# A change to a kernel

A Trainium2 kernel in Tile. Each change is traced through the code before it is run; then its result is given, and at the end why.

## The inputs

From the reference program:

~~~python
D_MODEL = 1024
BATCH = 1
SEQ = 256
DEPTH = 1
HEAD_DIM = 64
ROT_DIM = HEAD_DIM // 4
ROPE_THETA = 500000.0
QBLK = 128
DA_HEADS = 4
DA_V_DIM = 2 * HEAD_DIM
DA_QK_W = DA_HEADS * 2 * HEAD_DIM
DA_V_W = DA_HEADS * DA_V_DIM
DIL_PAIRS = ((128, 1), (512, 4), (2048, 16))
DIL_GROUPS = len(DIL_PAIRS)
DIL_HEADS = 8
DIL_W = DIL_HEADS * HEAD_DIM
IN_COLS = 2 * DA_QK_W + DA_V_W + 3 * DIL_GROUPS * DIL_W + 2 * D_MODEL
N_EXPERTS = 32
TOP_K = 4
D_FF = D_MODEL
SWIGLU_ALPHA = 1.702
SWIGLU_LIMIT = 7.0
MOE_BLK = 128
DN_ALPHA = (2 * DEPTH) ** 0.25
DN_BETA = (8 * DEPTH) ** -0.25
EPS = 1e-5
kernel_name = "hybrid_diffattn_dilated_moe_deepnorm"
_drawn_inputs = setup_inputs
def setup_inputs(seed: int = 0) -> dict:
    key = jax.random.key(seed)
    ks = jax.random.split(key, 24)
    f32 = jnp.float32
    L = DEPTH
    def nrm(k, shape, scale):
        return jax.random.normal(k, shape, f32) * scale
    return {
        "x": nrm(ks[0], (BATCH, SEQ, D_MODEL), 1.0),
        "w_in": nrm(ks[1], (L, D_MODEL, IN_COLS), D_MODEL ** -0.5),
        "b_gate": nrm(ks[2], (L, 2 * D_MODEL), 0.02),
        "lam_q1": nrm(ks[3], (L, HEAD_DIM), 0.1),
        "lam_k1": nrm(ks[4], (L, HEAD_DIM), 0.1),
        "lam_q2": nrm(ks[5], (L, HEAD_DIM), 0.1),
        "lam_k2": nrm(ks[6], (L, HEAD_DIM), 0.1),
        "subln_g": 1.0 + nrm(ks[7], (L, DA_V_DIM), 0.02),
        "w_oa": nrm(ks[8], (L, DA_V_W, D_MODEL), DA_V_W ** -0.5),
        "w_ob": nrm(ks[9], (L, DIL_W, D_MODEL), DIL_W ** -0.5),
        "w_o": nrm(ks[10], (L, D_MODEL, D_MODEL), DN_BETA * D_MODEL ** -0.5),
        "ln1_g": 1.0 + nrm(ks[11], (L, D_MODEL), 0.02),
        "ln1_b": nrm(ks[12], (L, D_MODEL), 0.02),
        "w_router": nrm(ks[13], (L, D_MODEL, N_EXPERTS), D_MODEL ** -0.5),
        "b_router": nrm(ks[14], (L, N_EXPERTS), 0.01),
        "w_gu": nrm(ks[15], (L, N_EXPERTS, D_MODEL, 2 * D_FF), D_MODEL ** -0.5),
        "b_gu": nrm(ks[16], (L, N_EXPERTS, 2 * D_FF), 0.02),
        "w_down": nrm(ks[17], (L, N_EXPERTS, D_FF, D_MODEL), DN_BETA * D_FF ** -0.5),
        "b_down": nrm(ks[18], (L, N_EXPERTS, D_MODEL), 0.02),
        "ln2_g": 1.0 + nrm(ks[19], (L, D_MODEL), 0.02),
        "ln2_b": nrm(ks[20], (L, D_MODEL), 0.02),
    }
def setup_inputs(seed=0):
    import zlib
    import numpy as np
    out = dict(_drawn_inputs(seed))
    spreads = {}
    factors = {'b_gate': 7.744,
     'lam_q1': 4.492,
     'lam_k1': 3.65,
     'lam_q2': 8.0,
     'subln_g': 5.358,
     'b_router': 4.492,
     'b_gu': 8.0,
     'b_down': 6.44,
     'ln2_g': 2.835,
     'ln2_b': 2.949}
    for name, (base, spread) in spreads.items():
        noise = np.random.default_rng([zlib.crc32(name.encode()), seed]).standard_normal(out[name].shape)
        drawn = base * np.exp(spread * noise) if base else spread * noise
        out[name] = __import__('jax').numpy.asarray(drawn.astype(out[name].dtype))
    for name, factor in factors.items():
        out[name] = (out[name] * factor).astype(out[name].dtype)
    return out
~~~

## The kernel

This version passes the check below. Parts that the changes do not touch are left out, as marked.

~~~python
from contextlib import ExitStack
import concourse.bass as bass
import concourse.tile as tile
from concourse import mybir
from concourse._compat import with_exitstack
F32 = mybir.dt.float32
F32R = mybir.dt.float32r
BF = mybir.dt.bfloat16
I32 = mybir.dt.int32
U32 = mybir.dt.uint32
AF = mybir.ActivationFunctionType
OP = mybir.AluOpType
AX = mybir.AxisListType
PSUM = bass.MemoryType.PSUM
T = 256
D = 1024
NE = 32
ALPHA = 2.0 ** 0.25
EPS = 1e-5
# ... lines 20 to 23 left out
NST = 2
C_ID, C_TRI, C_IO0, C_IO1 = 0, 128, 256, 384
# ... lines 26 to 33 stand in the diff
    nc = tc.nc
    def bcast(ap):
        return bass.AP(tensor=ap.tensor, offset=ap.offset, ap=[[0, 128]] + [list(a) for a in ap.ap])
# ... lines 37 to 43 stand in the diff
        nc.sync.dma_start(xt[:, k:k + 2], x_t[:, k:k + 2])
        nc.sync.dma_start(w0[:, k * 512:k * 512 + 1024], wmix[0, :, k * 512:k * 512 + 1024])
    cst = cp.tile([128, NCONST], F32)
    nc.sync.dma_start(cst, consts)
    ident = cst[:, C_ID:C_ID + 128]
    mhalf = cst[:, C_NH:C_NH + 1]
    x1 = xp.tile([128, 2, D], F32)
    def wchunk(i):
        if i == 0:
            return w0
        w = ringa.tile([128, 4096], F32, tag="slot", name="w")
        nc.sync.dma_start(w, wmix[i])
        return w
    tri = cp.tile([128, 128], BF)
    nc.vector.tensor_copy(tri, cst[:, C_TRI:C_TRI + 128])
    ones = cp.tile([128, 128], BF)
    nc.vector.memset(ones, 1.0)
# ... lines 61 to 76 stand in the diff
        nc.scalar.copy(h, src)
        nc.vector.tensor_tensor(l, src, h.bitcast(F32), op=OP.subtract)
    for k in range(8):
        split(xh[:, k], xl[:, k], xt[:, k])
    lsum = cp.tile([128, 4], F32)
    scr = sc.tile([128, 64], F32, tag="ya", name="scr")
    pending = []
    def product(ah, al, w, kk, n, outs):
        def go(k0, first, last):
            wv = w.rearrange("p (k n) -> p k n", k=kk)
            for k in range(kk):
                if k == kk * 3 // 4:
                    while pending:
# ... lines 90 to 92 left out
                    h = ws.tile([128, 512], F32R, tag="wh", name="wh")
                    l = ws.tile([128, 512], F32R, tag="wl", name="wl")
# ... lines 95 to 103 left out
    def proj(i):
        acc = [ps1.tile([128, 512], F32, tag="acc", name="acc", bufs=4) for _ in range(2)]
# ... lines 106 to 108 left out
    def proj_qk(i):
        acc = proj(i)
# ... lines 111 to 127 left out
                p = ps1.tile([128, 4, 128], F32, tag="tp", name="tp", bufs=2)
# ... lines 129 to 133 left out
    def proj_v(i):
        acc = proj(i)
# ... lines 136 to 144 left out
    nc.sync.dma_start(lamt.rearrange("p a d -> p (a d)"), bcast(lam))
    nc.sync.dma_start(slg, bcast(subln))
    va = proj_v(2)
    for j in range(2):
        nc.vector.tensor_tensor_reduce(scr, lamt[:, 2 * j], lamt[:, 2 * j + 1], scale=1.0, scalar=0.0,
                                       op0=OP.mult, op1=OP.add, accum_out=lsum[:, j:j + 1])
    nc.scalar.activation(lsum[:, 0:2], lsum[:, 0:2], AF.Exp)
    nc.vector.tensor_scalar(lsum[:, 2:3], lsum[:, 0:1], lsum[:, 1:2], LAMBDA_INIT, op0=OP.subtract, op1=OP.add)
# ... lines 153 to 160 stand in the diff
        for c in range(2):
            s = ps1.tile([128, 2, T], F32, tag="s", name="s", bufs=2)
            rs = slice(c * 64, c * 64 + 64)
            for t in range(2):
                nc.tensor.matmul(s[:, t], qa[rs, h, t * 128:t * 128 + 128], ka[rs, h, :], start=True, stop=True)
            for t in range(2):
                i = 2 * c + t
                nc.vector.tensor_tensor_reduce(e[:, c, t], s[:, t], msk[:, t, 0:256], scale=1.0, scalar=-3e38,
                                               op0=OP.add, op1=OP.max, accum_out=st[:, i:i + 1])
        nc.vector.tensor_scalar(st[:, 4:8], st[:, 0:4], -0.125, None, op0=OP.mult)
# ... lines 171 to 178 left out
        p = ps1.tile([128, 2, 2, 128], F32, tag="tp", name="tp", bufs=2)
# ... lines 180 to 194 left out
        nc.vector.tensor_scalar(sq[:, 2:4], sq[:, 0:2], 1.0 / 128, EPS, op0=OP.mult, op1=OP.add)
        nc.gpsimd.tensor_tensor(sq[:, 4:6], sq[:, 2:4], mhalf.to_broadcast([128, 2]), op=OP.pow)
        p2 = ps1.tile([128, 2, 128], F32, tag="tp", name="tp", bufs=2)
        for t in range(2):
            nc.vector.scalar_tensor_tensor(ya[:, t], o[:, t], sq[:, 4 + t:5 + t], slg, op0=OP.mult, op1=OP.mult)
            nc.tensor.transpose(p2[:, t], ya[:, t], ident)
        split(yah[:, h], yal[:, h], p2.rearrange("p a b -> p (a b)"))
    qg, kg, vg = [], [], []
    for g in range(3):
# ... lines 204 to 211 stand in the diff
            ts = slice(t * 128, t * 128 + 128)
            ss = [ps1.tile([128, 512], F32, tag="s", name="s", bufs=2) for _ in range(2)]
            for g, cs, ks in ((0, slice(0, 256), slice(0, 256)), (1, slice(256, 384), ts), (2, slice(384, 512), ts)):
                for j in range(2):
                    rs = slice(j * 64, j * 64 + 64)
                    nc.tensor.matmul(ss[j][:, cs], qg[g][rs, c, ts], kg[g][rs, c, ks], start=True, stop=True)
            eT = []
            for j in range(2):
                e = sc.tile([128, 512], F32, tag="e", name="ed", bufs=2)
                st = sc.tile([128, 4], F32, tag="std", name="std", bufs=3)
                nc.vector.tensor_tensor_reduce(e, ss[j], msk[:, t, 256:768], scale=1.0, scalar=-3e38,
                                               op0=OP.add, op1=OP.max, accum_out=st[:, 0:1])
                nc.vector.tensor_scalar(st[:, 1:2], st[:, 0:1], -0.125, None, op0=OP.mult)
                nc.scalar.activation(e, e, AF.Exp, bias=st[:, 1:2], scale=0.125, accum_out=st[:, 2:3])
                nc.vector.reciprocal(st[:, 3:4], st[:, 2:3])
                nc.vector.tensor_scalar(e, e, st[:, 3:4], None, op0=OP.mult)
                p = ps1.tile([128, 4, 128], F32, tag="tp", name="tp", bufs=2)
                for k in range(4):
                    nc.tensor.transpose(p[:, k], e[:, k * 128:k * 128 + 128], ident)
                eT.append(sc.tile([128, 4, 128], F32, tag="pT", name="eT"))
                nc.scalar.copy(eT[j], p)
            for k in range(4):
                v = (vg[0][:, 0], vg[0][:, 1], vg[1][:, t], vg[2][:, t])[k]
                for j in range(2):
# ... lines 236 to 258 stand in the diff
        for k in ks:
            for c in cs:
                h, l = alloc(k, c)
                split(h, l, wv[:, k, c * 512:c * 512 + 512])
                out[k, c] = (h, l)
        return out
    def three(o, ah, al, hl, k, t, first, last):
        ts = slice(t * 128, t * 128 + 128)
        nc.tensor.matmul(o, ah[:, k, ts], hl[0], start=first, stop=False)
        nc.tensor.matmul(o, ah[:, k, ts], hl[1], start=False, stop=False)
        nc.tensor.matmul(o, al[:, k, ts], hl[0], start=False, stop=last)
    def fresh(k, c):
        h = ws.tile([128, 512], F32R, tag="wh", name="wh")
        l = ws.tile([128, 512], F32R, tag="wl", name="wl")
        return h, l
    def accs():
        return [[ps1.tile([128, 512], F32, tag="acc", name="acc", bufs=4) for _ in range(2)] for _ in range(2)]
# ... lines 276 to 283 stand in the diff
            for k in range(4):
                hl = pieces(w, [k], [c], fresh)[k, c]
                for t in range(2):
                    three(acc[t][c], yh, yl, hl, k, t, k == 0, k == 3)
            for t in range(2):
                g = gates[:, t, 2 * b + c]
                nc.vector.scalar_tensor_tensor(g, g, 1.0, acc[t][c], op0=OP.add, op1=OP.mult)
                if b == 1:
                    nc.vector.tensor_tensor(g, g, gates[:, t, c], op=OP.add)
                    p = ps1.tile([128, 4, 128], F32, tag="tp", name="tp", bufs=2)
                    for k in range(4):
                        nc.tensor.transpose(p[:, k], g[:, k * 128:k * 128 + 128], ident)
                    h = mh[:, 4 * c:4 * c + 4, t * 128:t * 128 + 128]
# ... lines 297 to 446 stand in the diff
        e = bass.ds(nc.sync.value_load(idx, min_val=0, max_val=NE - 1), 1)
        return [w[e].rearrange("o p f -> (o p) f") for w in EW]
    def fetch(w, s, n, parts=1):
        for i in range(parts):
            sl = slice(i * n // parts, (i + 1) * n // parts)
            nc.sync.dma_start(w[:, sl], s[:, sl])
    filled = [0]
    def fill():
        i = filled[0]
        filled[0] += 1
        if i >= len(ITEMS):
            return
        if ITEMS[i] == "norm":
            norm_table(i)
            return
        j, c = ITEMS[i]
        if c == 0:
            src[j] = sources(j, order[0:1, j:j + 1] if j >= NST else None)
        n = 4112 if c == 0 else 4096
# ... lines 466 to 490 stand in the diff
                nc.tensor.transpose(p[:, t], og[:, t], ident)
            nc.scalar.copy(ogT, p)
# ... lines 493 to 499 stand in the diff
                for t in range(2):
                    nc.tensor.matmul(p[:, i, 0:n], x1[:, t, (k + i) * 128:(k + i) * 128 + 128], oh[:, t, 0:n],
                                     start=t == 0, stop=t == 1)
# ... lines 503 to 509 stand in the diff
        return bias
    def expert_in(ws_, xg, b, n, act, done):
        g = psg.tile([128, 512], F32, tag="gu", name="gu")
# ... lines 513 to 519 stand in the diff
            if done and k % 4 == 3:
                done()
# ... lines 522 to 537 stand in the diff
            nc.vector.scalar_tensor_tensor(act[:, 4 * n:4 * n + 4], h[:, :, 1], 1.0, sg, op0=OP.add, op1=OP.mult)
        later(2, flip)
    def expert_out(ws_, act, ogT, done):
        d = psg.tile([128, 512], F32, tag="gu", name="dn")
# ... lines 542 to 545 left out
                                 start=k == 0, stop=k == 7)
        for k in range(8):
# ... lines 548 to 554 stand in the diff
                                  for n in range(2)])
    y = psy.tile([128, 2, 2, 512], F32)
    touched = set()
    def add_to_y(lhs, rhs, t, n):
        nc.tensor.matmul(y[:, t, n], lhs, rhs, start=(t, n) not in touched, stop=False, skip_group_check=True)
        touched.add((t, n))
    def cols(a, k, j):
        return [a[:, k + t, j:j + 1] for t in range(2)]
    def io(b):
        return cst[:, C_IO0 + 128 * b:C_IO0 + 128 * b + 128]
    key = cp.tile([128, NE], F32)
    col = cp.tile([NE, 4], F32)
# ... lines 567 to 592 left out
    def sort_b():
# ... lines 594 to 598 left out
    def gates_of_four():
# ... lines 600 to 603 left out
        for t in range(2):
            nc.vector.tensor_scalar(gw[:, t], gw[:, t], gs[:, 4 + t:5 + t], None, op0=OP.mult)
            nc.vector.tensor_tensor(eq[:, t], eq[:, t], gw[:, t][:, :, None].to_broadcast([128, 4, NE]), op=OP.mult)
            nc.vector.tensor_reduce(rg[:, 2 + t], eq[:, t].rearrange("p j e -> p e j"), axis=AX.X, op=OP.add)
    def sort_c():
        p = psm.tile([NE, 4, 128], F32, tag="m", name="prt")
        for j in range(4):
            nc.tensor.transpose(p[:, j], rg[:, j], ident)
        nc.vector.tensor_copy(rgT, p)
    def sort_d():
        p = psm.tile([128, 4, NE], F32, tag="m", name="prs")
        for j in range(4):
# ... lines 616 to 626 stand in the diff
        for m in range(1, 4):
            nc.gpsimd.tensor_scalar(ov[:, 2], ov[:, 0], 64.0 * m, None, op0=OP.is_gt)
            nc.gpsimd.tensor_tensor(ov[:, 1], ov[:, 1], ov[:, 2], op=OP.add)
        nc.gpsimd.memset(cums, 0.0)
        nc.gpsimd.tensor_copy(cums[:, 0, 1:], ov[:, 1])
        for m in range(5):
            s = 1 << m
            a, b = cums[:, m % 2], cums[:, (m + 1) % 2]
            nc.gpsimd.tensor_copy(b[:, 1:1 + s], a[:, 1:1 + s])
# ... lines 636 to 679 stand in the diff
                later(2, lambda t=t, n=n: (add_to_y(rgT[:, 2 + t], bdn[:, n * 512:n * 512 + 512], t, n),
# ... lines 681 to 697 stand in the diff
                residual()
            if n == 1 and j + 1 < NE:
                prepare(j + 1)
        for b in range(nb):
            w6 = [chunks.get((j, c)) for c in range(6)]
            expert_out(w6, acts[b], ogTs[b], fill if b == nb - 1 else None)
    drain()
    lnt = chunks["norm"]
# ... lines 706 to 714 stand in the diff
            nc.vector.tensor_scalar(sel[:, 1], cum[:, 0:NE], cnt, -64.0, op0=OP.subtract, op1=OP.mult)
            nc.vector.tensor_tensor(sel[:, 1], sel[:, 1], cap, op=OP.add)
            for i, row in enumerate([oc[:, 0], sel[:, 1], rgs[:, 0], rgs[:, 1], rgs[:, 2], rgs[:, 3]]):
                nc.vector.tensor_tensor_reduce(sel[:, 2], sel[:, 0], row, scale=1.0, scalar=0.0, op0=OP.mult,
                                               op1=OP.add, accum_out=val[:, i:i + 1])
            nc.vector.tensor_copy(ei, val[:, 0:1])
            for t in range(2):
                nc.vector.tensor_scalar(val[:, 2 + t:3 + t], val[:, 2 + t:3 + t], val[:, 1:2], None, op0=OP.subtract)
            sr = sources(NE, ei[0:1, 0:1])
# ... lines 724 to 739 stand in the diff
            expert_out(w6, act, ogT, None)
            drain()
            nc.vector.tensor_scalar(cnt, cnt, 1.0, None, op0=OP.add)
    for t in range(2):
        stt = cp.tile([128, 2, 6], F32, tag="bns", name="bns", bufs=2)
        mv = cp.tile([128, 4], F32, tag="mv", name="mv", bufs=2)
        for c in range(2):
            nc.vector.bn_stats(stt[:, c], y[:, t, c])
        norm_end(stt, mv)
        hs = [x1[:, t, c * 512:c * 512 + 512] for c in range(2)]
        gb = [(lnt[:, c * 512:c * 512 + 512], lnt[:, D + c * 512:D + c * 512 + 512]) for c in range(2)]
# ... lines 751 to 768 left out
def _layout(inputs):
# ... lines 770 to 789 left out
    bias = inputs["b_gu"][0].reshape(NE, 2, 8, 128).transpose(0, 3, 2, 1).reshape(NE, 128, 16)
# ... lines 791 to 793 left out
    dn = inputs["w_down"][0].reshape(NE, 2, 4, 128, D).transpose(1, 0, 3, 2, 4).reshape(2, NE, 128, 4096)
# ... lines 795 to 802 left out
    c[:, C_IOE:C_IOE + NE] = p[:NE]
# ... lines 804 to 806 left out
    for t in range(2):
        c[:, C_CC + 16 * t:C_CC + 16 * t + 16] = np.concatenate([cos[t], cos[t]], axis=1)
        c[:, C_SS + 16 * t:C_SS + 16 * t + 16] = np.concatenate([-sin[t], sin[t]], axis=1)
    e = np.arange(NE)
    key = (31 - e) + np.where(e < NST, 65536.0 * (NST - e), 0.0)
    c[:, C_KEY:C_KEY + NE] = key
    c[:NE, C_KEYC] = key
# ... lines 814 to 819 stand in the diff
    m = np.full((2, 128, 768), NEG, np.float32)
    q = order.reshape(2, 128, 1)
    k = order.reshape(1, 1, T)
    m[:, :, 0:256][k <= q] = 0.0
    m[:, :, 256:512][(k <= q) & (q - k <= 128)] = 0.0
    ks = order.reshape(2, 1, 128)
    m[:, :, 512:640][(ks <= q) & ((q - ks) % 4 == 0)] = 0.0
    m[:, :, 640:768][(ks <= q) & ((q - ks) % 16 == 0)] = 0.0
    a["masks"] = m.transpose(1, 0, 2)
    return a, order
_ARGS = ["x_tok", "x_t", "wmix", "b_gate", "lam", "subln", "ln", "lnc", "w_r", "b_r", "wg0", "wg1", "wg2", "wg3", "wd0",
         "wd1", "b_down", "consts", "masks"]
def kernel(**inputs):
# ... lines 833 to 838 left out
    for name in _ARGS:
        a = np.ascontiguousarray(laid[name])
        arrays[f"in_{name}_dram"] = a
        args.append(nc.dram_tensor(f"in_{name}_dram", a.shape, mybir.dt.from_np(a.dtype), kind="ExternalInput").ap())
    args.append(nc.dram_tensor("out_0_dram", (2, 128, D), F32, kind="ExternalOutput").ap())
# ... lines 844 to 850 left out
~~~

## The check

Each version is built for the chip and then run in the instruction-level simulator with its race detector on. The run must end, and the outputs must be finite and agree with the reference within bounds. A version can fail by a data race, a semaphore race, a deadlock, NaN or inf, wrong values, a read of memory that it has not written, or a refusal by the build. The simulator fills memory that was never written with NaN and refuses most reads of bytes that still belong to an earlier tile. Tile gives a tile its slot at its first write; tiles of one tag take their slots in the order in which the code first writes them, while other ready work may be reordered; a deadlock over slots is found when the kernel is built.

## Change 1, to the kernel above

~~~diff
--- before.py
+++ after.py
@@ -26,8 +26,8 @@
 C_CC, C_SS = 512, 544
 C_KEY, C_POS, C_CAP = 576, 608, 640
 C_KEYC, C_ECOL = 672, 673
-C_NH, C_IOE, C_FOLD = 674, 675, 707
-NCONST = 739
+C_NH, C_IOE, C_FOLD, C_ONE = 674, 675, 707, 739
+NCONST = 740
 @with_exitstack
 def layer(ctx: ExitStack, tc: tile.TileContext, x_tok, x_t, wmix, b_gate, lam, subln, ln, lnc, w_r, b_r,
           wg0, wg1, wg2, wg3, wd0, wd1, b_down, consts, masks, out):
@@ -37,7 +37,7 @@
     cp = ctx.enter_context(tc.tile_pool(name="cp", bufs=1, side="left"))
     ringa = ctx.enter_context(tc.tile_pool(name="ringa", bufs=3, side="left"))
     xp = ctx.enter_context(tc.tile_pool(name="xp", bufs=1, side="right"))
-    wk0 = ctx.enter_context(tc.tile_pool(name="wk0", bufs=1, side="right"))
+    gp = ctx.enter_context(tc.tile_pool(name="gp", bufs=1, side="right"))
     xt = ringa.tile([128, 8, T], F32, tag="slot", name="xt")
     w0 = ringa.tile([128, 4096], F32, tag="slot", name="w")
     for k in range(0, 8, 2):
@@ -61,16 +61,17 @@
     mix = ExitStack()
     att = ExitStack()
     mp = mix.enter_context(tc.tile_pool(name="mp", bufs=1, side="right"))
-    ws = mix.enter_context(tc.tile_pool(name="ws", bufs=3, side="right"))
+    ws = mix.enter_context(tc.tile_pool(name="ws", bufs=4, side="right"))
     ap = att.enter_context(tc.tile_pool(name="ap", bufs=1, side="left"))
     sc = att.enter_context(tc.tile_pool(name="sc", bufs=2, side="left"))
     ps1s = ExitStack()
     ps1 = ps1s.enter_context(tc.tile_pool(name="ps1", bufs=1, space=PSUM))
     msk = ap.tile([128, 2, 768], F32)
-    bc = mp.tile([128, 2, D], F32, tag="bc", name="bgate")
-    wr = mp.tile([128, 8, NE], F32, tag="wr", name="wr")
+    wr = mp.tile([128, 8, NE], F32, name="wr")
     brow = mp.tile([128, NE], F32, name="brow")
+    csr = mp.tile([128, NE], F32, name="csr")
     wrg = mp.tile([128, 8, NE], F32, name="wrg")
+    bc = mp.tile([128, D], F32, tag="bc", name="bgate")
     xh = mp.tile([128, 8, T], F32R, tag="ah", name="xh")
     xl = mp.tile([128, 8, T], F32R, tag="al", name="xl")
     def split(h, l, src):
@@ -153,8 +154,11 @@
     neglam = lsum[:, 3:4]
     nc.vector.tensor_scalar(neglam, lsum[:, 2:3], -1.0, None, op0=OP.mult)
     nc.vector.tensor_scalar(slg, slg, 1.0 - LAMBDA_INIT, None, op0=OP.mult)
-    yah = mp.tile([128, 4, T], F32R, tag="yah", name="yah")
-    yal = mp.tile([128, 4, T], F32R, tag="yal", name="yal")
+    g0 = gp.tile([128, 4112], F32, tag="g0", name="g0")
+    g1 = gp.tile([128, 4112], F32, tag="g1", name="g1")
+    gates = g0[:, 0:4096].rearrange("p (t g n) -> p t g n", t=2, g=4)
+    yah, yal, ybh, ybl = [g1[:, i * 1024:i * 1024 + 1024].bitcast(F32R).rearrange("p (k n) -> p k n", k=4)
+                          for i in range(4)]
     for h in range(4):
         e = sc.tile([128, 2, 2, T], F32, tag="e", name="e", bufs=2)
         st = sc.tile([128, 16], F32, tag="st", name="st")
@@ -204,8 +208,6 @@
         qg.append(proj_qk(3 + 3 * g))
         kg.append(proj_qk(4 + 3 * g))
         vg.append(proj_v(5 + 3 * g))
-    ybh = mp.tile([128, 4, T], F32R, tag="ybh", name="ybh")
-    ybl = mp.tile([128, 4, T], F32R, tag="ybl", name="ybl")
     for c in range(4):
         o = ps1.tile([128, 2, 128], F32, tag="acc", name="o", bufs=4)
         for t in range(2):
@@ -236,23 +238,23 @@
                     nc.tensor.matmul(o[j * 64:j * 64 + 64, t], v[:, c * 128 + j * 64:c * 128 + j * 64 + 64], eT[j][:, k],
                                      start=k == 0, stop=k == 3)
         split(ybh[:, c], ybl[:, c], o.rearrange("p a b -> p (a b)"))
-    gates = mp.tile([128, 2, 4, 512], F32, tag="gates", name="gates")
-    nc.sync.dma_start(bc.rearrange("p a d -> p (a d)"), bcast(b_gate))
+    nc.sync.dma_start(bc, bcast(b_gate[0:D]))
     nc.sync.dma_start(x1, x_tok)
     nc.sync.dma_start(wr, w_r)
     lncol = cp.tile([128, 2, 8], F32, name="lncol")
     nc.sync.dma_start(lncol, lnc)
     nc.sync.dma_start(brow, bcast(b_r))
     nc.gpsimd.tensor_tensor(wrg, wr, lncol[:, 0][:, :, None].to_broadcast([128, 8, NE]), op=OP.mult)
-    def proj_gate(g):
+    def proj_gate(g, bc):
         acc = proj(12 + g)
         for t in range(2):
-            nc.vector.tensor_tensor(gates[:, t, g], acc[t], bc[:, g // 2, (g % 2) * 512:(g % 2) * 512 + 512],
+            nc.vector.tensor_tensor(gates[:, t, g], acc[t], bc[:, (g % 2) * 512:(g % 2) * 512 + 512],
                                     op=OP.add)
             nc.scalar.activation(gates[:, t, g], gates[:, t, g], AF.Tanh, scale=0.5)
     att.close()
     ringb = ExitStack()
     ringbp = ringb.enter_context(tc.tile_pool(name="ringb", bufs=4, side="left", reuse_waits="tile"))
+    wk0 = ringb.enter_context(tc.tile_pool(name="wk0", bufs=1, side="left", reuse_waits="tile"))
     def pieces(w, ks, cs, alloc):
         wv = w.rearrange("p (k n) -> p k n", k=4)
         out = {}
@@ -276,8 +278,11 @@
     mh = mp.tile([128, 8, T], F32R, tag="ah", name="mh")
     ml = mp.tile([128, 8, T], F32R, tag="al", name="ml")
     for b, (yh, yl) in enumerate(((yah, yal), (ybh, ybl))):
-        proj_gate(2 * b)
-        proj_gate(2 * b + 1)
+        if b:
+            bc = mp.tile([128, D], F32, tag="bc", name="bgate")
+            nc.sync.dma_start(bc, bcast(b_gate[D:]))
+        proj_gate(2 * b, bc)
+        proj_gate(2 * b + 1, bc)
         acc = accs()
         w = wchunk(16 + b)
         for c in range(2):
@@ -297,150 +302,23 @@
                     nc.scalar.activation(h, p, AF.Copy, scale=0.5)
                     nc.vector.scalar_tensor_tensor(ml[:, 4 * c:4 * c + 4, t * 128:t * 128 + 128], p, 0.5,
                                                    h.bitcast(F32), op0=OP.mult, op1=OP.subtract)
-    lnt = mp.tile([128, 2, D], F32, tag="bc", name="ln1t")
-    nc.sync.dma_start(lnt.rearrange("p a d -> p (a d)"), bcast(ln[0].rearrange("a d -> (a d)")))
-    p = ps1.tile([128, NE], F32, tag="s", name="bw", bufs=2)
+    p = ps1.tile([128, 2, NE], F32, tag="s", name="bw", bufs=2)
     for k in range(8):
-        nc.tensor.matmul(p, lncol[:, 1, k:k + 1].to_broadcast([128, 128]), wr[:, k], start=k == 0, stop=k == 7)
-    nc.vector.tensor_tensor(brow, brow, p, op=OP.add)
-    acc = accs()
-    w = wchunk(18)
-    for k in range(4):
-        for c in range(2):
-            hl = pieces(w, [k], [c], fresh)[k, c]
-            for t in range(2):
-                three(acc[t][c], mh, ml, hl, k, t, k == 0, False)
-    w = wchunk(19)
-    w3h = mp.tile([128, 4, 2, 512], F32R, tag="gates", name="w3h")
-    w3l = [mp.tile([128, 2, 512], F32R, tag=n, name="w3l") for n in ("yah", "yal", "ybh", "ybl")]
-    hls = pieces(w, range(4), range(2), lambda k, c: (w3h[:, k, c], w3l[k][:, c]))
-    for t in range(2):
-        for c in range(2):
-            for k in range(4):
-                three(acc[t][c], mh, ml, hls[k, c], 4 + k, t, False, k == 3)
-    lg = cp.tile([128, 2, NE], F32)
-    top = cp.tile([128, 2, 8], F32)
-    tix = cp.tile([128, 2, 8], U32)
-    tixf = cp.tile([128, 2, 4], F32)
-    eq = mp.tile([128, 2, 4, NE], F32, tag="wr", name="eq")
-    mkb = cp.tile([128, 2, NE], BF)
-    io32 = cst[:, C_IOE:C_IOE + NE]
-    pr = ps1.tile([128, 2, NE], F32, tag="s", name="pr", bufs=2)
-    rg = cp.tile([128, 4, NE], F32)
-    oh0 = wk0.tile([128, 2, 64 * NST], F32, name="oh0")
-    xg0 = wk0.tile([128, 8, 64 * NST], F32, name="xg0")
-    def normed(t, c):
-        if c == 0:
-            mvs[t] = (cp.tile([128, 2, 6], F32, tag="bns", name="bns", bufs=2),
-                      cp.tile([128, 4], F32, tag="mv", name="mv", bufs=2))
-        zs = x1[:, t, c * 512:c * 512 + 512]
-        nc.vector.scalar_tensor_tensor(zs, zs, ALPHA, acc[t][c], op0=OP.mult, op1=OP.add)
-        nc.vector.bn_stats(mvs[t][0][:, c], zs)
-    def norm_end(stt, mv):
-        nc.vector.bn_aggr(mv[:, 0:2], stt)
-        nc.vector.tensor_scalar(mv[:, 2:3], mv[:, 1:2], EPS, None, op0=OP.add)
-        nc.gpsimd.tensor_tensor(mv[:, 3:4], mv[:, 2:3], mhalf, op=OP.pow)
-    def norm_rows(t):
-        norm_end(*mvs[t])
-        for c in range(2):
-            z = x1[:, t, c * 512:c * 512 + 512]
-            nc.vector.tensor_scalar(z, z, mvs[t][1][:, 0:1], mvs[t][1][:, 3:4], op0=OP.subtract, op1=OP.mult)
-    def flip_rows(t):
-        out = []
-        for c in range(2):
-            p = ps1.tile([128, 4, 128], F32, tag="tp", name="tp", bufs=2)
-            for k in range(4):
-                nc.tensor.transpose(p[:, k], x1[:, t, (4 * c + k) * 128:(4 * c + k) * 128 + 128], ident)
-            zT = ws.tile([128, 4, 128], F32, tag="wl" if t else "wh", name="zT")
-            nc.scalar.copy(zT, p)
-            out.append(zT)
-        return out
-    def logits(t, zT):
-        lt = ps1.tile([128, 128], F32, tag="s", name="lt", bufs=2)
-        for c in range(2):
-            for k in range(4):
-                nc.tensor.matmul(lt[32 * k:32 * k + 32, :], wrg[:, 4 * c + k], zT[c][:, k], start=c == 0, stop=c == 1)
-        lts = ws.tile([128, 128], F32, tag="lts", name="lts", bufs=1)
-        nc.scalar.copy(lts, lt)
-        lp = ps1.tile([128, NE], F32, tag="tp", name="lp", bufs=2)
-        nc.tensor.matmul(lp, lts, cst[:, C_FOLD:C_FOLD + NE], start=True, stop=True)
-        return lp
-    def top4(t, lp):
-        nc.vector.tensor_tensor(lg[:, t], lp, brow, op=OP.add)
-        nc.vector.max(top[:, t], lg[:, t])
-        nc.vector.max_index(tix[:, t], top[:, t], lg[:, t])
-        nc.vector.tensor_copy(tixf[:, t], tix[:, t, 0:4])
-        nc.vector.tensor_tensor(eq[:, t], io32[:, None, :].to_broadcast([128, 4, NE]),
-                                tixf[:, t][:, :, None].to_broadcast([128, 4, NE]), op=OP.is_equal)
-        with nc.allow_low_precision("zeros and ones"):
-            nc.vector.tensor_reduce(mkb[:, t], eq[:, t].rearrange("p j e -> p e j"), axis=AX.X, op=OP.add)
-    def ranks(t):
-        if t:
-            nc.tensor.matmul(pr[:, 1], ones, mkb[:, 0], start=True, stop=False)
-        nc.tensor.matmul(pr[:, t], tri, mkb[:, t], start=not t, stop=True)
-        nc.vector.scalar_tensor_tensor(rg[:, t], pr[:, t], 1.0, mkb[:, t], op0=OP.add, op1=OP.mult)
-        for j in range(NST):
-            nc.vector.tensor_scalar(oh0[:, t, j * 64:j * 64 + 64], cst[:, C_IO0:C_IO0 + 64], rg[:, t, j:j + 1], None,
-                                    op0=OP.is_equal)
-    def first_rows(t):
-        for k in range(8):
-            nc.tensor.matmul(xg0p[k // 4][:, k % 4], x1[:, t, k * 128:k * 128 + 128], oh0[:, t],
-                             start=t == 0 and k % 4 == 0, stop=t == 1, skip_group_check=True)
-    def first_out():
-        for k in range(8):
-            g, b = lncol[:, 0, k:k + 1], lncol[:, 1, k:k + 1]
-            if k % 2:
-                nc.scalar.activation(xg0[:, k], xg0p[k // 4][:, k % 4], AF.Identity, bias=b, scale=g)
-            else:
-                nc.vector.tensor_scalar(xg0[:, k], xg0p[k // 4][:, k % 4], g, b, op0=OP.mult, op1=OP.add)
-    mvs = {}
-    man = ExitStack()
-    man.enter_context(tc.manual_schedule())
-    if True:
-        normed(0, 0)
-        normed(0, 1)
-        norm_rows(0)
-        normed(1, 0)
-        normed(1, 1)
-        norm_rows(1)
-        zT = flip_rows(0)
-        lp = logits(0, zT)
-        top4(0, lp)
-        zT = flip_rows(1)
-        lp = logits(1, zT)
-        xg0p = [ps1.tile([128, 4, 128], F32, tag="acc", name="xgp0", bufs=4) for _ in range(2)]
-        ranks(0)
-        first_rows(0)
-        top4(1, lp)
-        ranks(1)
-        first_rows(1)
-        first_out()
-    ps1s.close()
-    pb = ExitStack()
-    psm = pb.enter_context(tc.tile_pool(name="psm", bufs=2, space=PSUM, reuse_waits="tile"))
-    psg = pb.enter_context(tc.tile_pool(name="psg", bufs=2, space=PSUM, reuse_waits="tile"))
-    psy = pb.enter_context(tc.tile_pool(name="psy", bufs=1, space=PSUM, reuse_waits="tile"))
-    waiting = []
-    def step(f):
-        f()
-        for d in waiting:
-            d[0] -= 1
-        while waiting and waiting[0][0] <= 0:
-            waiting.pop(0)[1]()
-    def later(delay, f):
-        waiting.append([delay, f])
-    def drain():
-        while waiting:
-            waiting.pop(0)[1]()
+        nc.tensor.matmul(p[:, 0], lncol[:, 1, k:k + 1].to_broadcast([128, 128]), wr[:, k], start=k == 0, stop=k == 7)
+    for k in range(8):
+        nc.tensor.matmul(p[:, 1], cst[:, C_ONE:C_ONE + 1].to_broadcast([128, 128]), wrg[:, k], start=k == 0,
+                         stop=k == 7)
+    nc.vector.tensor_tensor(brow, brow, p[:, 0], op=OP.add)
+    nc.vector.tensor_copy(csr, p[:, 1])
     EW = [wg0, wg1, wg2, wg3, wd0, wd1]
-    SLOTS = [ringbp] * 4 + [ringa] * 3 + ["c"] * 2
+    B, A, C0, C1, DD = (ringbp, "slot"), (ringa, "slot"), (gp, "g0"), (gp, "g1"), (None, "slot")
+    SLOTS = [B, B, B, B, A, C0, C1, A, A, DD]
     ITEMS = [(j, c) for j in range(NE) for c in range(6)]
     ITEMS.insert(6 * (NE - 1), "norm")
     chunks, src = {}, {}
     def slot(i, n):
-        pool = SLOTS[i % len(SLOTS)]
-        w = (ringcp if pool == "c" else pool).tile([128, n], F32, tag="slot", name="w")
-        return w
+        pool, tag = SLOTS[i % len(SLOTS)]
+        return (pool or ringd).tile([128, n], F32, tag=tag, name="w")
     def sources(j, idx):
         if j < NST:
             return [e[j] for e in EW]
@@ -466,25 +344,174 @@
         w = slot(i, n)
         fetch(w, src[j][c], n, 4 if j == NE - 1 and c > 3 else 1)
         chunks[j, c] = w
+    acc = accs()
+    w = wchunk(18)
+    w19 = wchunk(19)
+    for _ in range(len(SLOTS) - 1):
+        fill()
+    for k in range(4):
+        for c in range(2):
+            hl = pieces(w, [k], [c], fresh)[k, c]
+            for t in range(2):
+                three(acc[t][c], mh, ml, hl, k, t, k == 0, False)
+    for k in range(4):
+        hl = pieces(w19, [k], [0], fresh)[k, 0]
+        for t in range(2):
+            three(acc[t][0], mh, ml, hl, 4 + k, t, False, k == 3)
+    lg = mp.tile([128, 2, NE], F32, name="lg")
+    lgs = mp.tile([128, 2, NE], F32, name="lgs")
+    top = cp.tile([128, 2, 8], F32)
+    tix = cp.tile([128, 2, 8], U32)
+    tixf = cp.tile([128, 2, 4], F32)
+    mkb = cp.tile([128, 2, NE], BF)
+    io32 = cst[:, C_IOE:C_IOE + NE]
+    rg = cp.tile([128, 4, NE], F32)
+    eq = mp.tile([128, 2, 4, NE], F32, tag="bc", name="eq")
+    oh0 = wk0.tile([128, 2, 64 * NST], F32, name="oh0")
+    xg0 = [wk0.tile([128, 2, 64 * NST], F32, name=f"xg0{k}") for k in range(4)]
+    mvs = [(cp.tile([128, 2, 6], F32, tag="bns", name="bns", bufs=2),
+            cp.tile([128, 5], F32, tag="mv", name="mv", bufs=2)) for _ in range(2)]
+    def normed(t, c):
+        zs = x1[:, t, c * 512:c * 512 + 512]
+        nc.vector.scalar_tensor_tensor(zs, zs, ALPHA, acc[t][c], op0=OP.mult, op1=OP.add)
+        nc.vector.bn_stats(mvs[t][0][:, c], zs)
+    def norm_end(stt, mv):
+        nc.vector.bn_aggr(mv[:, 0:2], stt)
+        nc.vector.tensor_scalar(mv[:, 2:3], mv[:, 1:2], EPS, None, op0=OP.add)
+        nc.gpsimd.tensor_tensor(mv[:, 3:4], mv[:, 2:3], mhalf, op=OP.pow)
+    def norm_shift(t, mv):
+        nc.vector.scalar_tensor_tensor(mv[:, 4:5], mv[:, 0:1], -1.0, mv[:, 3:4], op0=OP.mult, op1=OP.mult)
+        nc.vector.scalar_tensor_tensor(lgs[:, t], csr, mv[:, 4:5], brow, op0=OP.mult, op1=OP.add)
+    def norm_rows(t):
+        mv = mvs[t][1]
+        for c in range(2):
+            z = x1[:, t, c * 512:c * 512 + 512]
+            nc.scalar.activation(z, z, AF.Identity, bias=mv[:, 4:5], scale=mv[:, 3:4])
+    def flip_rows(t, c):
+        p = ps1.tile([128, 4, 128], F32, tag="tp", name="tp", bufs=2)
+        for k in range(4):
+            nc.tensor.transpose(p[:, k], x1[:, t, (4 * c + k) * 128:(4 * c + k) * 128 + 128], ident)
+        zT = ws.tile([128, 4, 128], F32, tag="wh", name="zT")
+        nc.scalar.copy(zT, p)
+        return zT
+    def logits(lt, zT, c):
+        for k in range(4):
+            nc.tensor.matmul(lt[32 * k:32 * k + 32, :], wrg[:, 4 * c + k], zT[:, k], start=c == 0, stop=c == 1)
+    def logits_end(lt):
+        lts = ws.tile([128, 128], F32, tag="lts", name="lts", bufs=2)
+        nc.scalar.copy(lts, lt)
+        lp = ps1.tile([128, NE], F32, tag="tp", name="lp", bufs=2)
+        nc.tensor.matmul(lp, lts, cst[:, C_FOLD:C_FOLD + NE], start=True, stop=True)
+        return lp
+    def top4(t, lp):
+        nc.vector.scalar_tensor_tensor(lg[:, t], lp, mvs[t][1][:, 3:4], lgs[:, t], op0=OP.mult, op1=OP.add)
+        nc.vector.max(top[:, t], lg[:, t])
+        nc.vector.max_index(tix[:, t], top[:, t], lg[:, t])
+        nc.vector.tensor_copy(tixf[:, t], tix[:, t, 0:4])
+        nc.vector.tensor_tensor(eq[:, t], io32[:, None, :].to_broadcast([128, 4, NE]),
+                                tixf[:, t][:, :, None].to_broadcast([128, 4, NE]), op=OP.is_equal)
+        with nc.allow_low_precision("zeros and ones"):
+            nc.vector.tensor_reduce(mkb[:, t], eq[:, t].rearrange("p j e -> p e j"), axis=AX.X, op=OP.add)
+    def ranks(t):
+        if t:
+            nc.tensor.matmul(pr[:, 1], ones, mkb[:, 0], start=True, stop=False)
+        nc.tensor.matmul(pr[:, t], tri, mkb[:, t], start=not t, stop=True)
+        nc.vector.scalar_tensor_tensor(rg[:, t], pr[:, t], 1.0, mkb[:, t], op0=OP.add, op1=OP.mult)
+        for j in range(NST):
+            nc.vector.tensor_scalar(oh0[:, t, j * 64:j * 64 + 64], cst[:, C_IO0:C_IO0 + 64], rg[:, t, j:j + 1], None,
+                                    op0=OP.is_equal)
+    def first_rows(t, ks):
+        for k in ks:
+            nc.tensor.matmul(xg0p[k // 2][:, k % 2], x1[:, t, k * 128:k * 128 + 128], oh0[:, t],
+                             start=t == 0 and k % 2 == 0, stop=t == 1, skip_group_check=True)
+    def first_out(i):
+        for u in range(2):
+            k = 2 * i + u
+            g, b = lncol[:, 0, k:k + 1], lncol[:, 1, k:k + 1]
+            if i % 2:
+                nc.scalar.activation(xg0[i][:, u], xg0p[i][:, u], AF.Identity, bias=b, scale=g)
+            else:
+                nc.vector.tensor_scalar(xg0[i][:, u], xg0p[i][:, u], g, b, op0=OP.mult, op1=OP.add)
+    man = ExitStack()
+    man.enter_context(tc.manual_schedule())
+    hls = pieces(w19, range(4), [1], fresh)
+    lt = [ps1.tile([128, 128], F32, tag="s", name="lt", bufs=2) for _ in range(2)]
+    normed(0, 0)
+    normed(1, 0)
+    for k in range(4):
+        three(acc[0][1], mh, ml, hls[k, 1], 4 + k, 0, False, k == 3)
+    logits(lt[0], flip_rows(0, 0), 0)
+    zT1 = flip_rows(1, 0)
+    normed(0, 1)
+    norm_end(*mvs[0])
+    norm_shift(0, mvs[0][1])
+    for k in range(2):
+        three(acc[1][1], mh, ml, hls[k, 1], 4 + k, 1, False, k == 3)
+    logits(lt[1], zT1, 0)
+    zT0 = flip_rows(0, 1)
+    for k in range(2, 4):
+        three(acc[1][1], mh, ml, hls[k, 1], 4 + k, 1, False, k == 3)
+    logits(lt[0], zT0, 1)
+    normed(1, 1)
+    norm_end(*mvs[1])
+    lp0 = logits_end(lt[0])
+    logits(lt[1], flip_rows(1, 1), 1)
+    norm_rows(0)
+    top4(0, lp0)
+    norm_shift(1, mvs[1][1])
+    lp1 = logits_end(lt[1])
+    norm_rows(1)
+    pr = ps1.tile([128, 2, NE], F32, tag="s", name="pr", bufs=2)
+    xg0p = [ps1.tile([128, 2, 128], F32, tag="acc", name="xgp0", bufs=4) for _ in range(4)]
+    ranks(0)
+    top4(1, lp1)
+    first_rows(0, range(4))
+    ranks(1)
+    first_rows(0, range(4, 8))
+    for i in range(4):
+        first_rows(1, [2 * i, 2 * i + 1])
+        first_out(i)
+    ps1s.close()
+    pb = ExitStack()
+    psy = pb.enter_context(tc.tile_pool(name="psy", bufs=1, space=PSUM, reuse_waits="tile"))
+    psm = pb.enter_context(tc.tile_pool(name="psm", bufs=2, space=PSUM, reuse_waits="tile"))
+    psg = pb.enter_context(tc.tile_pool(name="psg", bufs=2, space=PSUM, reuse_waits="tile"))
+    mix.close()
+    ex = ExitStack()
+    ringd = ex.enter_context(tc.tile_pool(name="ringd", bufs=1, side="right", reuse_waits="tile"))
+    wk = ex.enter_context(tc.tile_pool(name="wk", bufs=1, side="right", reuse_waits="tile"))
+    waiting = []
+    def step(f):
+        f()
+        for d in waiting:
+            d[0] -= 1
+        while waiting and waiting[0][0] <= 0:
+            waiting.pop(0)[1]()
+    def later(delay, f):
+        waiting.append([delay, f])
+    def drain():
+        while waiting:
+            waiting.pop(0)[1]()
     def norm_table(i):
-        w = slot(i, 2 * D)
+        w = slot(i, 2 * D + 512)
         chunks["norm"] = w
-        lrow = wk.tile([4, 512], F32, tag="gt", name="lrow", bufs=2)
-        nc.scalar.dma_start(lrow, ln[1])
-        def part(i):
-            p = psm.tile([128, 512], F32, tag="m", name="lnp")
-            nc.tensor.matmul(p, ident[0:4, i:i + 1].to_broadcast([4, 128]), lrow, start=True, stop=True)
-            nc.scalar.copy(w[:, i * 512:i * 512 + 512], p)
+        nc.sync.dma_start(w[0:4, 2 * D:], ln[1])
+    def spread(lrow, i):
+        p = psm.tile([128, 512], F32, tag="m", name="lnp")
+        nc.tensor.matmul(p, ident[0:4, i:i + 1].to_broadcast([4, 128]), lrow, start=True, stop=True)
+        return p
+    def norm_spread():
+        w = chunks["norm"]
         for i in range(4):
-            later(2, lambda i=i: part(i))
+            later(3, lambda i=i: nc.scalar.copy(w[:, i * 512:i * 512 + 512], spread(w[0:4, 2 * D:], i)))
     def onehot(rank, io, oh):
         for t in range(2):
             nc.vector.tensor_scalar(oh[:, t], io[:, 0:64], rank[t], None, op0=OP.is_equal)
     def weighted(rank, gate, io):
-        og = wk.tile([128, 2, 128], F32, tag="og", name="og", bufs=2)
+        og = wk.tile([128, 2, 128], F32, tag="og", name="og")
         for t in range(2):
             nc.vector.tensor_scalar(og[:, t], io, rank[t], gate[t], op0=OP.is_equal, op1=OP.mult)
-        ogT = wk.tile([128, 2, 128], F32, tag="ogT", name="ogT", bufs=3)
+        ogT = wk.tile([128, 2, 128], F32, tag="ogT", name="ogT", bufs=2)
         def flip():
             p = psm.tile([128, 2, 128], F32, tag="m", name="ogp")
             for t in range(2):
@@ -493,7 +520,7 @@
         later(2, flip)
         return ogT
     def gather(oh, n):
-        xg = wk.tile([128, 8, 128], F32, tag="xg", name="xg", bufs=3)
+        xg = wk.tile([128, 8, 128], F32, tag="xg", name="xg", bufs=2)
         def half(k):
             p = psm.tile([128, 4, 128], F32, tag="m", name="xgp")
             for i in range(4):
@@ -503,7 +530,7 @@
             nc.vector.tensor_copy(xg[:, k:k + 4, 0:n], p[:, :, 0:n])
         later(1, lambda: half(0))
         later(1, lambda: half(4))
-        return xg
+        return lambda k: xg[:, k]
     def bias_of(ws_):
         bias = cp.tile([128, 16], F32, tag="bgu", name="bgu", bufs=3)
         nc.gpsimd.tensor_copy(bias, ws_[0][:, 4096:4112])
@@ -513,7 +540,7 @@
         def pair(k):
             w = ws_[2 * n + k // 4][:, (k % 4) * 1024:(k % 4) * 1024 + 1024]
             for u in range(2):
-                nc.tensor.matmul(g[u * 64:u * 64 + 64, :], xg[:, k, b * 64:b * 64 + 64], w[:, u * 512:u * 512 + 512],
+                nc.tensor.matmul(g[u * 64:u * 64 + 64, :], xg(k)[:, b * 64:b * 64 + 64], w[:, u * 512:u * 512 + 512],
                                  start=k == 0, stop=k == 7)
         for k in range(8):
             step(lambda: pair(k))
@@ -522,16 +549,16 @@
         return g
     def expert_in_end(bias, g, n, act):
         bias = bias[:, 8 * n:8 * n + 8].rearrange("p (c u) -> p c u", u=2)
-        gt = wk.tile([128, 512], F32, tag="gt", name="gt", bufs=2)
+        gt = wk.tile([128, 512], F32, tag="gt", name="gt", bufs=3)
         nc.scalar.copy(gt, g)
         def flip():
             p = psm.tile([128, 4, 2, 64], F32, tag="m", name="gup")
             for c in range(4):
                 nc.tensor.transpose(p[:, c].rearrange("p u s -> p (u s)"), gt[:, c * 128:c * 128 + 128], ident)
-            h = wk.tile([128, 4, 2, 64], F32, tag="h", name="h", bufs=2)
+            h = wk.tile([128, 4, 2, 64], F32, tag="h", name="h")
             nc.vector.tensor_tensor(h, p, bias[:, :, :, None].to_broadcast([128, 4, 2, 64]), op=OP.add)
             nc.vector.tensor_scalar(h[:, :, 0], h[:, :, 0], 7.0, None, op0=OP.min)
-            sg = wk.tile([128, 4, 64], F32, tag="sg", name="sg", bufs=2)
+            sg = wk.tile([128, 4, 64], F32, tag="sg", name="sg")
             nc.scalar.activation(sg, h[:, :, 0], AF.Sigmoid, scale=1.702)
             nc.vector.tensor_scalar(h[:, :, 1], h[:, :, 1], 7.0, -7.0, op0=OP.min, op1=OP.max)
             nc.vector.tensor_tensor(sg, sg, h[:, :, 0], op=OP.mult)
@@ -548,7 +575,7 @@
             step(lambda: pair(k))
             if done and k % 4 == 3:
                 done()
-        dn = wk.tile([128, 512], F32, tag="dn", name="ds_", bufs=2)
+        dn = wk.tile([128, 512], F32, tag="gt", name="ds_", bufs=3)
         nc.scalar.copy(dn, d)
         for t in range(2):
             later(2, lambda t=t: [add_to_y(ogT[n * 64:n * 64 + 64, t], dn[n * 64:n * 64 + 64, :], t, n)
@@ -616,11 +643,16 @@
             nc.tensor.matmul(p[:, j], rgT[:, j], perm, start=True, stop=True)
         nc.vector.tensor_copy(rgs, p)
     def scale_rows():
-        for t in range(2):
-            for c in range(2):
-                h = slice(c * 512, c * 512 + 512)
-                nc.vector.tensor_tensor(x1[:, t, h], x1[:, t, h], lnt[:, 0, h], op=OP.mult)
-                nc.vector.tensor_tensor(x1[:, t, h], x1[:, t, h], lnt[:, 1, h], op=OP.add)
+        lrow = wk.tile([4, 512], F32, tag="gt", name="lrow", bufs=3)
+        nc.sync.dma_start(lrow, ln[0])
+        def part(c, i):
+            p = spread(lrow, 2 * i + c)
+            for t in range(2):
+                z = x1[:, t, c * 512:c * 512 + 512]
+                nc.vector.tensor_tensor(z, z, p, op=(OP.mult, OP.add)[i])
+        for c in range(2):
+            for i in range(2):
+                later(3, lambda c=c, i=i: part(c, i))
     def overflow():
         nc.gpsimd.tensor_tensor(ov[:, 0], oc[:, 1], cap, op=OP.subtract)
         nc.gpsimd.tensor_scalar(ov[:, 1], ov[:, 0], 0.0, None, op0=OP.is_gt)
@@ -636,44 +668,31 @@
             nc.gpsimd.tensor_tensor(b[:, 1 + s:], a[:, 1 + s:], a[:, 1:1 + NE - s], op=OP.add)
         nc.gpsimd.tensor_copy(nov, cum[:, NE:NE + 1])
         nc.gpsimd.memset(cnt, 0.0)
-    for _ in range(7):
-        fill()
+    bdn = wk.tile([NE, D], F32, tag="xg", name="bdn", bufs=2)
+    nc.sync.dma_start(bdn, b_down)
     gates_of_four()
     later(1, sort_a)
-    later(2, sort_b)
-    later(2, sort_c)
-    later(2, sort_d)
-    w6 = [chunks[0, c] for c in range(6)]
-    bias0 = bias_of(w6)
-    psum0 = expert_in(w6, xg0, 0, 0, None, None)
-    assert not waiting
+    later(4, sort_b)
+    later(1, sort_c)
+    later(3, sort_d)
     scale_rows()
     overflow()
-    mix.close()
-    ex = ExitStack()
-    ringcp = ex.enter_context(tc.tile_pool(name="ringc", bufs=2, side="right", reuse_waits="tile"))
-    wk = ex.enter_context(tc.tile_pool(name="wk", bufs=2, side="right", reuse_waits="tile"))
-    fill()
-    fill()
-    fill()
     fill()
     blocks = [(j, b) for j, (_, nb) in enumerate(SCHED) for b in range(nb)]
-    place = {(j, 0): (xg0, j) for j in range(NST)}
+    place = {(j, 0): (lambda k: xg0[k // 2][:, k % 2], j) for j in range(NST)}
     def prepare(j):
         for b in range(SCHED[j][1]):
             if (j, b) not in place:
                 i = blocks.index((j, b))
                 two = blocks[i:i + 2]
-                oh = wk.tile([128, 2, 128], F32, tag="oh", name="oh", bufs=2)
+                oh = wk.tile([128, 2, 128], F32, tag="oh", name="oh")
                 for i, (jj, bb) in enumerate(two):
                     onehot(cols(rgs, 0, jj), io(bb), oh[:, :, i * 64:i * 64 + 64])
                 xg = gather(oh, 64 * len(two))
                 for i, jb in enumerate(two):
                     place[jb] = (xg, i)
     def residual():
-        bdn = wk.tile([NE, D], F32, tag="xg", name="bdn", bufs=3)
-        nc.scalar.dma_start(bdn, b_down)
-        aid = wk.tile([128, 128], F32, tag="og", name="aid", bufs=2)
+        aid = wk.tile([128, 128], F32, tag="oh", name="aid")
         nc.vector.tensor_scalar(aid, ident, ALPHA, None, op0=OP.mult)
         for t in range(2):
             for n in range(2):
@@ -681,17 +700,16 @@
                                            add_to_y(aid, x1[:, t, n * 512:n * 512 + 512], t, n)))
     for j, (_, nb) in enumerate(SCHED):
         w6 = [chunks.get((j, c)) for c in range(6)]
-        acts = [wk.tile([128, 8, 64], F32, tag="act", name="act", bufs=3) for _ in range(nb)]
+        acts = [wk.tile([128, 8, 64], F32, tag="act", name="act", bufs=2) for _ in range(nb)]
         ogTs = []
-        bias = bias_of(w6) if j else bias0
+        bias = bias_of(w6)
+        if j == NE - 1:
+            norm_spread()
         for n in range(2):
             for b in range(nb):
                 xg, i = place[j, b]
                 w6 = [chunks.get((j, c)) for c in range(6)]
-                if (j, n) == (0, 0):
-                    expert_in_end(bias, psum0, n, acts[b])
-                else:
-                    expert_in_end(bias, expert_in(w6, xg, i, n, acts[b], fill if b == nb - 1 else None), n, acts[b])
+                expert_in_end(bias, expert_in(w6, xg, i, n, acts[b], fill if b == nb - 1 else None), n, acts[b])
                 if n == 0:
                     ogTs.append(weighted(cols(rgs, 0, j), cols(rgs, 2, j), io(b)))
             if n == 0 and j == 1:
@@ -706,9 +724,9 @@
     n_over = nc.values_load(nov[0:1, 0:1], min_val=0, max_val=48)
     with tc.If(n_over > 0):
         with tc.For_i(0, n_over, 1):
-            sel = wk.tile([128, 3, NE], F32, tag="sel", name="sel", bufs=1)
-            val = wk.tile([128, 8], F32, tag="val", name="val", bufs=1)
-            ei = wk.tile([128, 1], I32, tag="ei", name="ei", bufs=1)
+            sel = wk.tile([128, 3, NE], F32, tag="og", name="sel")
+            val = cp.tile([128, 8], F32, tag="val", name="val")
+            ei = cp.tile([128, 1], I32, tag="ei", name="ei")
             nc.vector.tensor_scalar(sel[:, 0], cum[:, 1:], cnt, None, op0=OP.is_gt)
             nc.vector.tensor_scalar(sel[:, 1], cum[:, 0:NE], cnt, None, op0=OP.is_le)
             nc.vector.tensor_tensor(sel[:, 0], sel[:, 0], sel[:, 1], op=OP.mult)
@@ -724,16 +742,16 @@
             w6 = []
             for c in range(6):
                 n = 4112 if c == 0 else 4096
-                w = slot(len(SLOTS) - 2 + c, n)
+                w = slot((0, 1, 2, 3, 4, 7)[c], n)
                 fetch(w, sr[c], n)
                 w6.append(w)
-            oh = wk.tile([128, 2, 128], F32, tag="oh", name="oh", bufs=2)
+            oh = wk.tile([128, 2, 128], F32, tag="oh", name="oh")
             rank = [val[:, 2 + t:3 + t] for t in range(2)]
             onehot(rank, io(0), oh[:, :, 0:64])
             ogT = weighted(rank, [val[:, 4 + t:5 + t] for t in range(2)], io(0))
             xg = gather(oh, 64)
             drain()
-            act = wk.tile([128, 8, 64], F32, tag="act", name="act", bufs=3)
+            act = wk.tile([128, 8, 64], F32, tag="act", name="act", bufs=2)
             bias = bias_of(w6)
             for n in range(2):
                 expert_in_end(bias, expert_in(w6, xg, 0, n, act, None), n, act)
@@ -814,6 +832,7 @@
     c[:NE, C_ECOL] = e
     c[:, C_POS:C_POS + NE] = [r for r, _ in SCHED]
     c[:, C_NH] = -0.5
+    c[:, C_ONE] = 1.0
     c[:, C_FOLD:C_FOLD + NE] = p[:, None] % NE == p[None, :NE]
     c[:, C_CAP:C_CAP + NE] = [64 * n for _, n in SCHED]
     a["consts"] = c
~~~

### Trace

1. Hunks in order.
 - Constants: column 739, C_ONE, is added and NCONST becomes 740.
 - Pools: `gp` replaces `wk0` on the right side, and `wk0` moves left beside `ringb`.
 - `ws` goes from 3 to 4 buffers per tag. `bc` halves to [128, D]; `csr` is new.
 - `gates` becomes a view of `g0`; `yah, yal, ybh, ybl` become views of `g1`.
 - `proj_gate` takes `bc`; a second `bc` tile is loaded for `b == 1`.
 - The bias matmul gains a column-sum half in PSUM tag "s".
 - `SLOTS` has ten entries. Nine `fill()` calls move before the last projection.
 - The tail of the projection, norm, logits and top-4 is interleaved under `tc.manual_schedule()`; all `zT` tiles take tag "wh".
 - Pools `psy, psm, psg, ringd, wk` are reopened in another order; `norm_table`, `scale_rows`, `residual`, the buffers in `wk` and the overflow loop are adapted.

2. Constants. `c[:, C_ONE] = 1.0` writes column 739 on all 128 partitions, and `nc.sync.dma_start(cst, consts)` loads the whole row. The matmul operand `cst[:, C_ONE:C_ONE + 1].to_broadcast([128, 128])` is F32 from SBUF, as is `wrg`, which gpsimd has written. This place is closed by the `NCONST = 740` line.

3. Views of `g1`. Four ranges of 1024 floats start at 0, 1024, 2048 and 3072 and end at 4096, inside 4112. Each holds 4 × 256 values, so the reshape fits. `split(yah[:, h], ...)` for h 0..3 and `split(ybh[:, c], ...)` for c 0..3 write them all before the `b` loop. `gates` uses 2·4·512 = 4096 of `g0`. The shapes agree.

4. Gate bias. For b = 0, `bc[:, (g % 2) * 512 ...]` reads columns 0..1023 from `b_gate[0:D]`. For b = 1 the new tile with tag "bc" takes `b_gate[D:]`, and g = 2, 3 read the same columns. The DMA into the reused slot follows the reads of g = 0, 1, which come earlier in code. Closed.

5. Bias and column sums. `p[:, 0]` and `p[:, 1]` share a bank, but the first group of eight matmuls finishes before the second group's start. By the Trainium skill's page "PSUM — Partial Sum Buffer" a start clears the written bits of the bank, not the data, so the first sum survives. With raw z, logits are rstd·(z·wrg) − mean·rstd·csr + brow. `norm_shift` forms mv[4] = −mean·rstd and lgs = csr·mv[4] + brow, and `top4` adds rstd·lp. The algebra holds.

6. The early fills. Items 0..8 are (0,0)..(0,5), (1,0)..(1,2), on slots B, B, B, B, A, C0, C1, A, A. C0 and C1 take `g0` and `g1` after the last mix reads. `ringa` has three slots: w17, w18 and w19 stand in them; item 4 follows w17, item 7 follows w18, item 8 follows w19. Is w19 free by then? Its last reads are `hls = pieces(w19, range(4), [1], fresh)`, inside the manual part. The DMA of item 8 can wait on the sync queue, since the splits on other engines need no later sync transfer. How the builder joins automatic instructions to the manual section is not printed, so this place stays open and carries no finding by itself.

7. The `wh` tag in the manual part. `fresh` gives `h = ws.tile([128, 512], F32R, tag="wh", ...)`. `ws` has `bufs=4`. `pieces(w19, range(4), [1], fresh)` yields k = 0, 1, 2, 3, hence four `h` tiles: every "wh" slot is occupied by hls[0,1] to hls[3,1]. Earlier occupants were consumed by the column-0 matmuls, so these four can be written.

8. Who reads those four, and when? In code order on TensorE:
 - `three(acc[0][1], mh, ml, hls[k, 1], 4 + k, 0, ...)` for k = 0..3 reads each once, for t = 0.
 - `logits(lt[0], flip_rows(0, 0), 0)`: four transposes into `p`, then four matmuls that read `zT`.
 - `zT1 = flip_rows(1, 0)`: four more transposes.
 - `for k in range(2): three(acc[1][1], mh, ml, hls[k, 1], 4 + k, 1, ...)`, and later k = 2, 3: the second readers of the same pieces, for t = 1.
 So not one of the four `h` tiles is released before the logits of (0, 0) stand in the TensorE order.

9. What does `zT` need? `zT = ws.tile([128, 4, 128], F32, tag="wh", name="zT")` is 512 floats in the same tag, the fifth tile against four slots. Its first write, `nc.scalar.copy(zT, p)`, must wait for hls[0,1].h to be released. That release needs `three(acc[1][1], ..., k = 0)`, whose first two matmuls read hl[0] and whose third reads it again. Those matmuls sit behind `logits(lt[0], zT, 0)` in code order, and that logits reads the `zT` that has no slot.

10. Is there an exit from the circle? The old block put `t` = 1 into "wl", but its pieces lived in `w3h` and `w3l`, and all products came before `flip_rows`; neither relief remains. Could the matmuls of acc[1][1] overtake? Automatic scheduling could do so, since they read `hls`, `mh` and `ml` and not `zT`. These lines follow `man.enter_context(tc.manual_schedule())`, which by its name keeps the written order, and the Trainium skill's TensorE page says MATMULs start and complete in program order once issued; only weight loads are pulled ahead. With the written order kept, the cycle is: zT copy → release of hls[0] → acc[1][1] matmul → logits(0, 0) → zT copy. Slots are assigned while building, so the builder meets it.

11. Remaining places, briefly. PSUM: ps1 has acc 4, tp 2, s 2, eight banks; afterwards psy 4, psm 2, psg 2, eight. `lt` is a pair in "s" and `pr` takes its slot after the copy of `lt[0]`. `xg0p` takes four "acc" banks once all four `normed` calls have read them; a start on the first k of each pair clears a bank that holds only that pair. `norm_rows` overwrites `x1` after both flips of its t.

12. The norm item has index 186, slot 186 % 10 = 6, `g1`, 4112 wide, and needs 2D + 512 = 2560. `bdn` holds one of two "xg" buffers until `residual`, at j = 1, before further gathers are prepared. `sel` is 96 floats in "og" (256). The lambda in `place` for xg0 indexes 2i + u consistently with `first_out`. No second fault shows here.

13. Weighing. The "wh" cycle is certain if the manual section keeps code order, and it comes at build time ahead of any run. The doubt is only how strict `manual_schedule` is. If TensorE work may be reordered, the cycle dissolves and the version probably passes. The forecast is a deadlock over the slots of "wh", found by the build.

Verdict before the run: it deadlocks (chance of passing: 20 in 100).

### Result

The version deadlocked.

~~~text
DeadlockException: Deadlock detected!
Tile zT_2726 (needed by I-2727, InstTensorCopy from kernel.py::395) is waiting for a slot of tag 'wh' of pool 'ws' (bufs=4); all of that tag's slots are held by wh_2687, wh_2691, wh_2695, wh_2699.
If the tiles on a line above must be live at the same time, raise bufs= for their tag or give some of them another tag.
  line 863, in kernel: with tile.TileContext(nc) as tc:
~~~

## Trying a fix

Steps 7 to 10 already found this fault. The message's `zT_2726` is the fifth "wh" tile, stopped at the copy of I-2727; `wh_2687` to `wh_2699` are the four `h` pieces of `hls`. The repair must place the last reads of two pieces before the first `zT`, without taking more SBUF.

~~~diff
--- before.py
+++ after.py
@@ -441,4 +441,6 @@
     for k in range(4):
         three(acc[0][1], mh, ml, hls[k, 1], 4 + k, 0, False, k == 3)
+    for k in range(2):
+        three(acc[1][1], mh, ml, hls[k, 1], 4 + k, 1, False, k == 3)
     logits(lt[0], flip_rows(0, 0), 0)
     zT1 = flip_rows(1, 0)
@@ -446,6 +448,4 @@
     norm_end(*mvs[0])
     norm_shift(0, mvs[0][1])
-    for k in range(2):
-        three(acc[1][1], mh, ml, hls[k, 1], 4 + k, 1, False, k == 3)
     logits(lt[1], zT1, 0)
     zT0 = flip_rows(0, 1)
~~~

Pieces 0 and 1 now have both readers before `flip_rows(0, 0)`, so the first two `zT` tiles have slots. The third can take the first one's slot after the logits of (0, 0), and the fourth the second's. Tile counts and SBUF totals stay the same, and each accumulator keeps its order of k. The remaining risk is a later slot cycle in the expert part, which this deadlock hid; the printed order of fills and reads there shows none. Chance of passing: 77 in 100.

The patched version read memory that it had not written, or went out of bounds.

~~~text
RuntimeError: Attempt to read data for sbuf tensor oc_2876 (id: 509) accessed memory that's uninitialized
~~~

### A second try, on top of the first

The run shows the first fault gone: the build passes the "wh" slots, and another fault now shows. The message names a read of `oc_2876`. Its printed reader in the set-up, `overflow()`, subtracts `cap` from `oc[:, 1]`. Change 1 dropped the early `expert_in(w6, xg0, ...)`, whose eight steps emptied `waiting` before `overflow()`, as `assert not waiting` confirmed. Now `later(1, sort_a)` to `later(3, sort_d)` only queue the sorting, and `overflow()` is emitted at once. The writer of `oc` is left out, likely in one of those sorts, so the read precedes it in code. The repair must emit the read after the sorts. Queueing `overflow` does so, since `waiting` pops from the front; a drain would undo the interleaving. `scale_rows` already queues its parts.

~~~diff
--- before.py
+++ after.py
@@ -677,5 +677,5 @@
     later(3, sort_d)
     scale_rows()
-    overflow()
+    later(1, overflow)
     fill()
     blocks = [(j, b) for j, (_, nb) in enumerate(SCHED) for b in range(nb)]
~~~

`step` removes only the head of `waiting`, so `overflow` is emitted after all four sorts and the four parts of `scale_rows`, within the first eight steps of expert 0. Its results `cum`, `nov` and `cnt` have printed readers only after the expert loop. `weighted` also comes after those steps, so `rgs` is written. A third fault may still hide in the one-buffer tags of `wk` or in left-out sorting lines, yet the printed order shows none. Chance of passing: 76 in 100.

The patched version passed the check.

The run confirms both patches together, not either hunk alone; the patched version was not run on a chip. They cure both faults for the check. The TensorE order no longer has products between the second flip and `logits(lt[1], zT1, 0)`. "must place the last reads of two pieces before the first `zT`" is false: one freed slot serves it, and the second `zT` can reuse that slot. That the sorts write `oc` is a guess at left-out lines. The message names no instruction, so that the failing read is the one in `overflow()` is inferred as well; the run that passed fits both.

## Why change 1 failed

The rule that decides the first fault, that a tile gets its slot at its first write, is the check's. In the passing kernel the w19 pieces lived in `w3h` and `w3l`, and all products preceded `flip_rows`, which protected these lines.

The runs showed a second fault behind it. `later` only appends a function to `waiting`; its instructions come into the program when `step` or `drain` pops it. A read emitted before the code that writes its bytes has no earlier write to wait for, and the check refuses most reads of unwritten memory. `assert not waiting` protected the call of `overflow()` before the change.

On a chip. The build stops while the instructions are being ordered, so no program exists and nothing reaches a chip.

The trace in hindsight. The first forecast, a deadlock, was right, and steps 7 to 10 reached its cause.

Step 9 is false where it says "whose first two matmuls read hl[0] and whose third reads it again": in `three` the first and third read `hl[0]`, the second reads `hl[1]`. Step 8's "reads each once" holds for calls of `three` only; each call reads the `h` tile in two matmuls. The cycle is unaffected.

Step 10's doubt on `manual_schedule` is settled for this case: the build found the cycle. Step 6's open place is unchanged in the patched version, which passed. Step 12's words "before further gathers are prepared" rest on `SCHED`, whose entries are not printed.

Step 12's "No second fault shows here" is false, and so is step 13's view that without the cycle the version probably passes. Once the cycle was gone, the first try stopped on a read of `oc`. The early call of `overflow()` stood in the printed change, and step 1 passed over the lost `assert not waiting`. Only the lines that write `oc` are not printed.

To carry over. When a change interleaves work under `tc.manual_schedule()` and lets new tiles share a tag with weight pieces, count at each new tile's first write the tiles of that tag, pieces and earlier new tiles alike, that still await a reader which sits in code order behind the new tile's own reader on the same engine; there must be fewer of them than `bufs`. When a change removes the steps that emptied a queue of deferred work, look for a direct call that reads what the queued functions write.
